# A change to a kernel

A Trainium2 kernel in raw Bass. Each change is traced through the code before it is run; then its result is given, and at the end why.

## The inputs

From the reference program:

~~~python
D_MODEL = 1024
BATCH = 1
SEQ = 128
DEPTH = 1
DEC_BATCH = 1
DEC_SEQ = 256
PAST_LEN = 128
GRID_W = 64
D_A = 1024
G_A = 8
CHUNK = 128
D_RNN = 1024
H_RNN = 8
BH_RNN = D_RNN // H_RNN
CONV_W = 4
RG_C = 8.0
N_EXPERTS = 16
EC_FACTOR = 2
D_FF = 2816
EPS = 1e-6
D_IN = 2 * D_A + 2 * D_RNN + 2 * D_MODEL
kernel_name = "hybrid_gmlp_rglru_ec_diffusion_step"
_drawn_inputs = setup_inputs
def setup_inputs(seed: int = 0) -> dict:
    key = jax.random.key(seed)
    ks = jax.random.split(key, 28)
    f32 = jnp.float32
    nrm = lambda k, shape, scale: jax.random.normal(k, shape, f32) * scale
    u_lam = jax.random.uniform(ks[20], (DEPTH, 2, D_RNN), f32, minval=0.9, maxval=0.999)
    s_lam = u_lam ** (1.0 / RG_C)
    return {
        "x_prompt": nrm(ks[0], (BATCH, SEQ, D_MODEL), 1.0),
        "x_sample": nrm(ks[1], (DEC_BATCH, DEC_SEQ, D_MODEL), 1.0),
        "state_rglru": nrm(ks[2], (DEC_BATCH, DEPTH, 2, D_RNN), 0.5),
        "c": nrm(ks[3], (DEC_BATCH, D_MODEL), 1.0),
        "c_ctx": nrm(ks[4], (D_MODEL,), 1.0),
        "w_ada": nrm(ks[5], (DEPTH, D_MODEL, 6 * D_MODEL), 0.5 * D_MODEL ** -0.5),
        "b_ada": nrm(ks[6], (DEPTH, 6 * D_MODEL), 0.02),
        "norm1_g": 1.0 + nrm(ks[7], (DEPTH, D_MODEL), 0.02),
        "norm2_g": 1.0 + nrm(ks[8], (DEPTH, D_MODEL), 0.02),
        "w_in": nrm(ks[9], (DEPTH, D_MODEL, D_IN), D_MODEL ** -0.5),
        "v_norm_g": 1.0 + nrm(ks[10], (DEPTH, D_A), 0.02),
        "w_spatial": nrm(ks[11], (DEPTH, G_A, CHUNK, CHUNK), CHUNK ** -0.5),
        "b_spatial": 1.0 + nrm(ks[12], (DEPTH, G_A, CHUNK), 0.02),
        "conv_w": nrm(ks[13], (DEPTH, CONV_W, D_RNN), CONV_W ** -0.5),
        "conv_b": nrm(ks[14], (DEPTH, D_RNN), 0.02),
        "rg_w_a": nrm(ks[15], (DEPTH, 2, H_RNN, BH_RNN, BH_RNN), BH_RNN ** -0.5),
        "rg_b_a": nrm(ks[16], (DEPTH, 2, D_RNN), 0.02),
        "rg_w_x": nrm(ks[17], (DEPTH, 2, H_RNN, BH_RNN, BH_RNN), BH_RNN ** -0.5),
        "rg_b_x": nrm(ks[18], (DEPTH, 2, D_RNN), 0.02),
        "rg_lambda": jnp.log(s_lam) - jnp.log1p(-s_lam),
        "w_br_a": nrm(ks[19], (DEPTH, D_A, D_MODEL), D_A ** -0.5),
        "w_br_b": nrm(ks[21], (DEPTH, D_RNN, D_MODEL), D_RNN ** -0.5),
        "w_out": nrm(ks[22], (DEPTH, D_MODEL, D_MODEL), D_MODEL ** -0.5),
        "w_router": nrm(ks[23], (DEPTH, D_MODEL, N_EXPERTS), D_MODEL ** -0.5),
        "w_gate_e": nrm(ks[24], (DEPTH, N_EXPERTS, D_MODEL, D_FF), D_MODEL ** -0.5),
        "w_up_e": nrm(ks[25], (DEPTH, N_EXPERTS, D_MODEL, D_FF), D_MODEL ** -0.5),
        "w_down_e": nrm(ks[26], (DEPTH, N_EXPERTS, D_FF, D_MODEL), D_FF ** -0.5),
        "final_norm_g": 1.0 + nrm(ks[27], (D_MODEL,), 0.02),
    }
def setup_inputs(seed=0):
    import zlib
    import numpy as np
    out = dict(_drawn_inputs(seed))
    spreads = {}
    factors = {'norm1_g': 5.637,
     'norm2_g': 8.0,
     'v_norm_g': 8.0,
     'b_spatial': 8.0,
     'rg_b_a': 8.0,
     'rg_b_x': 7.317,
     'final_norm_g': 3.126}
    for name, (base, spread) in spreads.items():
        noise = np.random.default_rng([zlib.crc32(name.encode()), seed]).standard_normal(out[name].shape)
        drawn = base * np.exp(spread * noise) if base else spread * noise
        out[name] = __import__('jax').numpy.asarray(drawn.astype(out[name].dtype))
    for name, factor in factors.items():
        out[name] = (out[name] * factor).astype(out[name].dtype)
    return out
~~~

## The kernel

This version passes the check below. Parts that the changes do not touch are left out, as marked.

~~~python
from contextlib import ExitStack
import concourse.bass as bass
from concourse import mybir
D = 1024
P = 128
KT = D // P
TILES = 3
NCTX, NLAT = 128, 256
NTOK = NCTX + NLAT
GRID_W = 64
NE = 16
PAIRS = NE // 2
D_FF = 2816
UW = 512
# ... lines 15 to 17 left out
SL = 32
# ... lines 19 to 21 left out
SLOTS = 9
SLOT_F = KT * UW
PH_SLOT0, PH_SLOTS = 5, 4
COLS, _at = {}, 0
for _name, _n in (("c", 2 * KT), ("norm1_g", KT), ("norm2_g", KT), ("b_ada", 6 * KT), ("v_norm_g", KT),
                  ("conv_w", CONV_W * KT), ("conv_b", KT), ("rg_b_a", 2 * KT), ("rg_b_x", 2 * KT),
                  ("rg_lambda", 2 * KT), ("state", 2 * KT)):
    COLS[_name] = (_at, _n)
# ... lines 30 to 43 stand in the diff
    WIDE[name] = len(_EVAC)
    _EVAC.extend(engines[i % len(engines)] for i in range(n))
_groups("hT", KT, "va")
# ... lines 47 to 55 stand in the diff
_groups("glB", KT, "a")
_groups("br_b", KT, "v")
_groups("out", 2 * TILES, "v")
_groups("h2T", KT, "va")
def emptied_by(engine, n):
    return sum(e == engine for e in _EVAC[:n])
# ... lines 62 to 66 left out
            PAIR_UNITS.append((_p, "down", _j - 1))
    PAIR_UNITS.append((_p, "down", NJ - 1))
# ... lines 69 to 75 stand in the diff
    F32, I32 = mybir.dt.float32, mybir.dt.int32
    ALU, ACT, AX = mybir.AluOpType, mybir.ActivationFunctionType, mybir.AxisListType
    ctx = ExitStack()
    with ctx:
        def sb(name, shape, dt=F32):
            return ctx.enter_context(nc.sbuf_tensor(name, shape, dt))
        def sem(name):
            return ctx.enter_context(nc.semaphore(name))
        ring = sb("ring", [P, SLOTS * SLOT_F])
        x = sb("x", [P, TILES, D])
        xh = sb("xh", [P, TILES, D])
        work = sb("work", [P, 6656])
        col = sb("col", [P, NCOLS])
        ident = sb("ident", [P, P])
        c32 = sb("c32", [P, KT, 32])
        selb = sb("selb", [P, 2, P])
        selg = sb("selg", [P, P])
        two_ones = sb("two_ones", [1, 32])
# ... lines 94 to 99 stand in the diff
        rstd = sb("rstd", [P, 4, TILES])
        half = sb("half", [P, 1])
        tiny = sb("tiny", [P, 1])
        ns = sb("ns", [P, 2, KT])
        wr = sb("wr", [P, KT, NE])
        iota_i = sb("iota_i", [P, SL], I32)
        iota = sb("iota", [P, SL])
        posm = sb("posm", [P, TILES, NE + 1])
        aff = sb("aff", [P, TILES, NE])
        smax = sb("smax", [P, 3, TILES])
        def part(tensor, at, n):
            return tensor[:, at:at + n]
        def chan(at):
            return part(ring, at, KT * NTOK).rearrange("p (k t) -> p k t", k=KT)
        W1 = KT * NTOK
        hT, xr, glA, xc, uT, grT = (chan(n * W1) for n in range(6))
        glB = xc
        vtok = part(ring, 2 * W1, TILES * D).rearrange("p (t d) -> p t d", t=TILES)
        merged = glA
        embt = part(ring, 2 * W1, 2 * D).rearrange("p (t d) -> p t d", t=2)
# ... lines 120 to 129 stand in the diff
        junk_f = xh[:, 1, :]
        def slot(s):
            return part(ring, s * SLOT_F, SLOT_F)
        def by_rows(s, width):
            return part(ring, s * SLOT_F, KT * width).rearrange("p (k n) -> p k n", k=KT)
        def by_ff(s, tiles):
            return part(ring, s * SLOT_F, tiles * D).rearrange("p (t n) -> p t n", t=tiles)
        HB = 2 * NTOK
        rbuf = [part(work, n * HB, HB).rearrange("p (d t) -> p d t", d=2) for n in range(2)]
# ... lines 139 to 144 stand in the diff
        lgT = work[0:NE, 3072:3072 + NTOK]
        affT = work[0:NE, 3456:3456 + NTOK]
        posT = work[0:NE, 3840:3840 + NTOK]
        onesT = work[0:NE, 4224:4224 + NTOK]
# ... lines 149 to 152 left out
        xgT = [part(work, UW * (1 + n), UW).rearrange("p (k s) -> p k s", k=KT) for n in range(2)]
        sgact = [part(work, UW * (3 + n), UW) for n in range(2)]
        actT = [part(work, 2560 + 256 * n, 256).rearrange("p (f s) -> p f s", f=4) for n in range(2)]
        o_pair = part(work, 3072, D)
        GT = part(work, 4096, 2 * P).rearrange("p (b t) -> p b t", b=2)
        S = [part(work, 5120 + 96 * n, 96).rearrange("p (t s) -> p t s", t=TILES) for n in range(2)]
# ... lines 159 to 164 stand in the diff
        consts = sem("consts")
        c32_ready = sem("c32_ready")
        link_v, link_p, link_a = sem("link_v"), sem("link_p"), sem("link_a")
        ms_ready, rstd_ready = sem("ms_ready"), sem("rstd_ready")
        xh_ready = sem("xh_ready")
        ada_mm, modp_ready, ada_out, mod_ready = sem("ada_mm"), sem("modp_ready"), sem("ada_out"), sem("mod_ready")
        wide_mm = sem("wide_mm")
        emptied = {"v": sem("emptied_v"), "a": sem("emptied_a")}
        lam_exp, lam_one, lam_ln, lam_ready = sem("lam_exp"), sem("lam_one"), sem("lam_ln"), sem("lam_ready")
        conv_done, tanh_done, om_ready, sqrt_done = sem("conv_done"), sem("tanh_done"), sem("om_ready"), sem("sqrt_done")
        gx_done, scan_done, yb_done = sem("gx_done"), sem("scan_done"), sem("yb_done")
        v_ready, ya_ready, merged_ready, x1_ready = sem("v_ready"), sem("ya_ready"), sem("merged_ready"), sem("x1_ready")
        ns_mm, ns_ready, out_done = sem("ns_mm"), sem("ns_ready"), sem("out_done")
        lg_mm, lg_ready, lg_tok, sub_ready, exp_ready = (sem(n) for n in ("lg_mm", "lg_ready", "lg_tok", "sub_ready", "exp_ready"))
        aff_ready, aff_mm, pos_ready, pos_mm = (sem(n) for n in ("aff_ready", "aff_mm", "pos_ready", "pos_mm"))
        s_ready, gather_mm, xg_ready, xgt_mm, xgt_ready = (sem(n) for n in ("s_ready", "gather_mm", "xg_ready", "xgt_mm", "xgt_ready"))
        xgt_scaled = sem("xgt_scaled")
        gu_mm, silu_done, act_done, actt_mm, actt_ready = (sem(n) for n in ("gu_mm", "silu_done", "act_done", "actt_mm", "actt_ready"))
        down_mm, o_ready, g_ready, gt_mm, gt_ready = (sem(n) for n in ("down_mm", "o_ready", "g_ready", "gt_mm", "gt_ready"))
        comb_mm, comb_added, y_ready = sem("comb_mm"), sem("comb_added"), sem("y_ready")
        def vcol(name, *shape):
            at, n = COLS[name]
# ... lines 187 to 194 left out
        def expert_loads(i, u):
            s = SLOT_ORDER[u % SLOTS]
            return s, 16 * (PH_LOADS[s] + u // SLOTS + 1) + i * (16 * (UPP // SLOTS))
        def phase_used(n):
# ... lines 199 to 216 stand in the diff
        block = ctx.enter_context(nc.Block())
        @block.sync
# ... lines 219 to 233 stand in the diff
                s, _ = expert_loads(i, u)
                if kind == "down":
                    dst = by_ff(s, w // P)
                    src = w_down[bass.ds(e, 1), f:f + w, :].rearrange("e (t p) n -> p (e t) n", p=P)
                else:
                    dst = by_rows(s, w)
                    src = (w_gate if kind == "gate" else w_up)[bass.ds(e, 1), :, f:f + w]
                    src = src.rearrange("e (k p) n -> p (e k) n", p=P)
                sp.dma_start(dst, src).then_inc(slot_in[s], 16)
            def used(kind, u):
# ... lines 244 to 258 stand in the diff
            def ahead(i, u):
                sp.wait_ge(*pair_used(i, u - SLOTS))
# ... lines 261 to 267 left out
            for t in range(TILES):
                sp.wait_ge(y_ready, t + 1)
                dst = y_prompt if t == 0 else y_sample[(t - 1) * P:t * P, :]
                sp.dma_start(dst, x[:, t, :]).then_inc(out_done, 16)
            sp.wait_ge(out_done, 16 * (TILES + 1))
        @block.gpsimd
        def _(pool):
            count = [0]
            def link(ins):
                count[0] += 1
                ins.then_inc(link_p, 1)
                pool.wait_ge(link_p, count[0])
# ... lines 280 to 297 left out
            def power(n):
                pool.wait_ge(ms_ready, n + 1)
                pool.tensor_tensor(rstd[:, n, :], ss[:, n, 0:TILES], half[:, 0:1].to_broadcast([P, TILES]),
                                   ALU.pow).then_inc(rstd_ready, 1)
            def gates_times_x(h):
                pool.wait_ge(emptied["a"], emptied_by("a", WIDE[f"rg{h}"] + 4))
# ... lines 304 to 307 left out
            def states_times_gr(h):
                pool.wait_ge(scan_done, h + 1)
                pool.wait_ge(emptied["a"], emptied_by("a", WIDE[f"gr{h}"] + 1))
# ... lines 311 to 313 left out
                pool.tensor_tensor(grT[:, h, :], grT[:, h, :], hs[:, 0, :], ALU.mult).then_inc(yb_done, 1)
# ... lines 315 to 320 left out
            for n in range(1, 4):
                power(n)
# ... lines 323 to 331 stand in the diff
            act.activation(c32[:, :, 0:2], vcol("c", KT, 2), ACT.Silu).then_inc(c32_ready, 1)
            act.wait_ge(lam_one, 1)
# ... lines 334 to 336 left out
            def take(n, out, src, func, **kw):
                act.wait_ge(wide_mm, n + 1)
                return act.activation(out, src, func, **kw).then_inc(emptied["a"], 1)
            def modulated(name, out, mod):
                for k in range(1, KT, 2):
                    n = WIDE[name] + k
                    act.wait_ge(wide_mm, n + 1)
                    for m, a, b in SETS:
                        ins = act.activation(out[:, k, a:b], bank[n % WIDE_BANKS][:, a:b], ACT.Identity,
                                             scale=mod[:, 0, k, m:m + 1], bias=mod[:, 1, k, m:m + 1])
                    ins.then_inc(emptied["a"], 1)
            act.wait_ge(mod_ready, 4)
            modulated("hT", hT, mod1)
# ... lines 350 to 355 stand in the diff
            def root(h):
                act.wait_ge(om_ready, h + 1)
                act.activation(om, om, ACT.Sqrt, bias=tiny[:, 0:1]).then_inc(sqrt_done, 1)
            act.wait_ge(lam_ready, 1)
# ... lines 360 to 365 stand in the diff
                n = WIDE[f"rg{b}"]
                for q in range(4):
                    d, buf, bias = q // 2, (rbuf, gibuf)[q % 2][b % 2], vcol(("rg_b_a", "rg_b_x")[q % 2], 2, KT)
                    take(n + q, buf[:, d, :], bank[(n + q) % WIDE_BANKS][:, 0:NTOK], ACT.Sigmoid,
                         bias=bias[:, d, b:b + 1])
                act.wait_ge(emptied["a"], emptied_by("a", n + 4))
# ... lines 372 to 374 left out
                if b >= 1:
                    root(b - 1)
# ... lines 377 to 388 stand in the diff
            act.wait_ge(wide_mm, WIDE["br_a"] + KT)
            act.dma_start(b_gates[:, 0:D], b_ada[:, 2 * D:3 * D]).then_inc(bg_in, 16)
            act.dma_start(b_gates[:, D:2 * D], b_ada[:, 5 * D:6 * D]).then_inc(bg_in, 16)
            act.wait_ge(gx_done, KT)
# ... lines 393 to 399 stand in the diff
            act.wait_ge(sub_ready, 1)
            act.activation(exl, exl, ACT.Exp).then_inc(exp_ready, 1)
# ... lines 402 to 407 left out
            act.wait_ge(gather_mm, NE + 1)
            act.dma_start(gfin, final_norm_g.to_broadcast([P, D])).then_inc(gf_in, 16)
        @block.vector
        def _(dve):
            count = [0]
            def link(ins):
                count[0] += 1
                ins.then_inc(link_v, 1)
                dve.wait_ge(link_v, count[0])
# ... lines 417 to 422 left out
            dve.tensor_scalar(lam[:, 2, :], lam[:, 1, :], 1.0, None, ALU.add).then_inc(lam_one, 1)
# ... lines 424 to 435 left out
            dve.wait_ge(emb_in, 16)
            dve.wait_ge(x_in, 32)
            link(dve.tensor_tensor(x[:, 1:3, :], x[:, 1:3, :], embt, ALU.add))
            def mean_square(n, sums=1):
                if sums == 2:
                    link(dve.tensor_tensor(ss[:, n, 0:TILES], ss[:, n, 0:TILES], ss[:, n, TILES:2 * TILES], ALU.add))
                dve.tensor_scalar(ss[:, n, 0:TILES], ss[:, n, 0:TILES], 1.0 / D, EPS, ALU.mult,
                                  ALU.add).then_inc(ms_ready, 1)
                dve.wait_ge(rstd_ready, n + 1)
# ... lines 445 to 447 left out
            def normed(n, out, src, signal):
                for t in range(TILES):
                    dve.tensor_scalar(out[:, t, :], src[:, t, :], rstd[:, n, t:t + 1], None,
                                      ALU.mult).then_inc(signal, 1)
            for t in range(TILES):
                squares(0, t, x[:, t, :], junk_x)
# ... lines 454 to 464 stand in the diff
                        dve.wait_ge(ada_out, base + m + 1)
                        if kind == 2:
                            dve.tensor_copy(g1b[:, m, hf * UW:(hf + 1) * UW], bank[5][:, :]).then_inc(mod_ready, 1)
                        else:
                            rows = slice(64 * hf, 64 * hf + 64)
                            dve.tensor_copy(g2s[rows, :], bank[5][rows, :]).then_inc(mod_ready, 1)
# ... lines 471 to 477 stand in the diff
                    dve.tensor_tensor(mod[:, 1, ks, :], got, bias, ALU.add).then_inc(mod_ready, 1)
                else:
                    link(dve.tensor_tensor(mod_raw[:, :, :], got, bias, ALU.add))
                    dve.scalar_tensor_tensor(out=mod[:, 0, ks, :], in0=mod_raw[:, :, :], scalar=1.0,
                                             in1=gain[:, ks].unsqueeze(2).to_broadcast([P, 4, 2]), op0=ALU.add,
                                             op1=ALU.mult).then_inc(mod_ready, 1)
            def modulated(name, out, mod):
                for k in range(0, KT, 2):
                    n = WIDE[name] + k
                    dve.wait_ge(wide_mm, n + 1)
# ... lines 488 to 490 left out
                    ins.then_inc(emptied["v"], 1)
            for u in ADA_FIRST:
                ada(u)
            dve.wait_ge(mod_ready, 4)
            modulated("hT", hT, mod1)
            for h in range(KT):
                dve.wait_ge(emptied["a"], emptied_by("a", WIDE["xr"] + h + 1))
                link(dve.tensor_scalar(xc[:, h, :], xr[:, h, :], cw[:, 2, h:h + 1], cb[:, h:h + 1], ALU.mult, ALU.add))
                for k in (0, 1, 3):
                    s = k - 2
                    for _, a, b in SETS:
                        lo, hi = max(a, a - s), min(b, b - s)
                        ins = dve.scalar_tensor_tensor(out=xc[:, h, lo:hi], in0=xr[:, h, lo + s:hi + s],
# ... lines 504 to 518 left out
            def scans(h):
# ... lines 520 to 522 left out
                if h >= 1:
                    dve.wait_ge(yb_done, h)
# ... lines 525 to 535 left out
            dve.wait_ge(emptied["a"], emptied_by("a", WIDE["v"] + 2 * TILES))
# ... lines 537 to 543 left out
            for g in range(KT):
                n = WIDE["spatial"] + g
                tmp = tmpc[:, g % 2, 0:NTOK]
                dve.wait_ge(wide_mm, n + 1)
                dve.scalar_tensor_tensor(out=three(tmp), in0=three(bank[n % WIDE_BANKS][:, 0:NTOK]),
                                         scalar=vcol("v_norm_g")[:, g:g + 1],
# ... lines 550 to 556 stand in the diff
                dve.wait_ge(wide_mm, n + 1)
# ... lines 558 to 564 stand in the diff
                tmp = tmpc[:, b % 2, 0:NTOK]
                dve.wait_ge(wide_mm, n + 1)
                dve.wait_ge(emptied["a"], emptied_by("a", WIDE["glB"] + b + 1))
                dve.tensor_tensor(tmp, glB[:, b, :], bank[n % WIDE_BANKS][:, 0:NTOK],
                                  ALU.mult).then_inc(emptied["v"], 1)
                dve.wait_ge(emptied["v"], emptied_by("v", n + 1))
                dve.tensor_tensor(merged[:, b, :], glA[:, b, :], tmp, ALU.add).then_inc(merged_ready, 1)
            for g in range(2 * TILES):
                n, t, hf = WIDE["out"] + g, g % TILES, g // TILES
                hs_ = slice(hf * UW, (hf + 1) * UW)
                dve.wait_ge(wide_mm, n + 1)
                dve.tensor_tensor(tmpo[:, g % 2, :], g1b[:, min(t, 1), hs_], bank[n % WIDE_BANKS][:, :],
                                  ALU.mult).then_inc(emptied["v"], 1)
                dve.wait_ge(emptied["v"], emptied_by("v", n + 1))
                dve.tensor_tensor(x[:, t, hs_], x[:, t, hs_], tmpo[:, g % 2, :], ALU.add).then_inc(x1_ready, 1)
            dve.wait_ge(x1_ready, 2 * TILES)
            for t in range(TILES):
                squares(2, t, x[:, t, :], junk_x)
            mean_square(2)
# ... lines 584 to 595 stand in the diff
            dve.wait_ge(exp_ready, 1)
            link(dve.tensor_reduce(smax[:, 1, :], exl, AX.X, ALU.add))
            link(dve.reciprocal(smax[:, 2, :], smax[:, 1, :]))
            dve.tensor_tensor(aff[:, :, :], exl, smax[:, 2, :].unsqueeze(2).to_broadcast([P, TILES, NE]),
# ... lines 600 to 606 stand in the diff
                    link(dve.max(top8[:, r, :], affT[:, a:b]))
                    link(dve.match_replace(out=affT[:, a:b], in_to_replace=top8[:, r, :], in_values=affT[:, a:b],
                                           imm_value=-1.0))
                    r += 1
            link(dve.tensor_scalar(maskT, affT, -1.0, None, ALU.is_equal))
            for _, a, b in SETS:
                last = dve.tensor_tensor_scan(posT[:, a:b], onesT[:, a:b], maskT[:, a:b], 0.0, ALU.mult, ALU.add)
# ... lines 614 to 620 stand in the diff
                                  ALU.is_equal).then_inc(s_ready, 1)
            def gathered():
                dve.tensor_copy(xg, bank[6][:, :]).then_inc(xg_ready, 1)
            def modulate(par, n):
                for m, rows in ((1, slice(0, SL)), (0, slice(SL, 2 * SL))):
                    got = bank[7][:, :].rearrange("p (b h s) -> p h b s", b=4, h=2)[:, :, :, rows]
# ... lines 627 to 637 left out
            def add_combined(c, n):
                t, hf = c // 2, c % 2
                dve.wait_ge(comb_mm, n + 1)
                hs_ = slice(hf * UW, (hf + 1) * UW)
                dve.tensor_tensor(x[:, t, hs_], x[:, t, hs_], comb_bank(c)[:, :], ALU.add).then_inc(comb_added, 1)
            def copy_act_t(n, j):
                dve.wait_ge(actt_mm, n + 3)
                dve.wait_ge(down_mm, n + 1)
                tiles = FCH[j][1] // P
# ... lines 647 to 656 stand in the diff
                                               (gt_mm, 1), (comb_added, 1))):
                dve.memset(lam[:, 0, n:n + 1], 0.0).then_inc(freed, uses)
            with dve.Fori(0, PAIRS) as i:
                for p in range(2):
# ... lines 661 to 697 left out
                    for q, row in enumerate((32 * p, 64 + 32 * p, 32 * p, 64 + 32 * p)):
                        src, hf = slice(32 * q, 32 * q + 32), q // 2
# ... lines 700 to 713 left out
        def _(pe):
            def unit_in(kind, u):
                n = UNIT_AT[kind, u]
                s = phase_slot(n)
                pe.wait_ge(slot_in[s], 16 * (n // PH_SLOTS + 1))
                return s
            def wide(n):
                if n >= WIDE_BANKS:
                    e = _EVAC[n - WIDE_BANKS]
                    pe.wait_ge(emptied[e], emptied_by(e, n - WIDE_BANKS + 1))
                return bank[n % WIDE_BANKS]
            def all_emptied(n):
                for e in "va":
                    pe.wait_ge(emptied[e], emptied_by(e, n))
            def transposed(name):
                for k in range(KT):
                    to = wide(WIDE[name] + k)
                    for t in range(TILES):
                        ins = pe.transpose(to[:, t * P:(t + 1) * P], xh[:, t, k * P:(k + 1) * P], ident[:, :])
                    ins.then_inc(wide_mm, 1)
            def channel_major(kind, u, src, name):
                s = unit_in(kind, u)
                w = by_rows(s, UW)
                for b in range(4):
                    channel_block(w, b, src, WIDE[name] + 4 * (u % 2) + b)
            def channel_block(w, b, src, n):
                to = wide(n)
                for k in range(KT):
                    ins = pe.matmul(to[:, 0:NTOK], w[:, k, b * P:(b + 1) * P], src[:, k, :],
                                    start=(k == 0), stop=(k == KT - 1))
                ins.then_inc(wide_mm, 1)
            def token_major(kind, u, src, name):
                s = unit_in(kind, u)
                w = by_rows(s, UW)
                for t in range(TILES):
                    n = WIDE[name] + TILES * (u % 2) + t
                    to = wide(n)
# ... lines 751 to 753 left out
                    ins.then_inc(wide_mm, 1)
            def ada_rows(u):
                q, gate = ADA_AT[u], u // 2 in (2, 5)
                s = unit_in("ada", u)
                w = by_rows(s, UW)
                if q >= 2:
                    pe.wait_ge(modp_ready, q - 1)
                to = bank[6 + q % 2]
                for k in range(KT):
                    j = k % 4
                    ins = pe.matmul(to[32 * j:32 * j + 32, :], c32[:, k, :], w[:, k, :], start=(k < 4),
                                    stop=(k >= 4 and not (gate and j == 0)))
                if gate:
                    at = (0 if u // 2 == 2 else D) + (u % 2) * UW
                    ins = pe.matmul(to[0:32, :], two_ones[:, :], b_gates[:, at:at + UW], start=False, stop=True)
                ins.then_inc(ada_mm, 1)
            def ada_sums(u):
                q, kind = ADA_AT[u], u // 2
                pe.wait_ge(modp_ready, q + 1)
                rows = modp[:, q % 2, :]
                if kind in (2, 5):
                    for m in range(2 if kind == 2 else 1):
                        pe.wait_ge(mod_ready, outs_before(q) + m)
                        pe.matmul(bank[5][:, :], selb[:, m, :] if kind == 2 else selg[:, :], rows, start=True,
                                  stop=True).then_inc(ada_out, 1)
# ... lines 779 to 786 stand in the diff
                    if a == units[0]:
                        ada_rows(a)
                    if b is not None:
                        ada_rows(b)
                    ada_sums(a)
            pe.wait_ge(consts, 1)
            pe.wait_ge(c32_ready, 1)
            ada(ADA_FIRST)
            pe.wait_ge(xh_ready, TILES)
            transposed("hT")
# ... lines 797 to 817 stand in the diff
                n = WIDE["spatial"] + g
                to = wide(n)
# ... lines 820 to 822 left out
                ins.then_inc(wide_mm, 1)
            channel_major("in", 8, hT, "glA")
            channel_major("in", 9, hT, "glA")
            pe.wait_ge(ya_ready, KT)
            channel_major("br_a", 0, uT, "br_a")
            channel_major("br_a", 1, uT, "br_a")
# ... lines 829 to 863 stand in the diff
                    for hf in range(2):
                        at = 64 * hf + (SL if t == 0 else 0)
                        ins = pe.matmul(bank[6][at:at + SL, :], S[par][:, t, :], xh[:, t, hf * UW:(hf + 1) * UW],
# ... lines 867 to 872 left out
            def combine(c):
                t, hf = c // 2, c % 2
                rows = slice(64, 128) if t == 0 else slice(0, 64)
                pe.matmul(comb_bank(c)[:, :], GT[rows, 1 if t == 2 else 0, :], o_pair[rows, hf * UW:(hf + 1) * UW],
                          start=True, stop=True).then_inc(comb_mm, 1)
            def gate_up(i, p, j):
# ... lines 879 to 881 left out
                for kind in ("gate", "up"):
                    s, loads = expert_loads(i, PAIR_AT[p, kind, j])
                    pe.wait_ge(slot_in[s], loads)
# ... lines 885 to 901 left out
            def down(i, p, j):
# ... lines 903 to 906 left out
                pe.wait_ge(slot_in[s], loads)
# ... lines 908 to 910 left out
                for f in range(tiles):
                    for q in range(2):
                        ins = pe.matmul(bank[4 + p][64 * q:64 * q + 64, :], actT[j % 2][:, f, :],
                                        w[:, f, q * UW:(q + 1) * UW], start=(j == 0 and f == 0),
# ... lines 915 to 923 stand in the diff
                    for j in range(NJ):
                        gate_up(i, p, j)
# ... lines 926 to 946 left out
                        if p == 1 and j == 3:
                            pe.wait_ge(g_ready, i * 2 + 2)
                            pe.transpose(bank[6][:, 0:P], G[:, 0:2, :, :].rearrange("p b e s -> p (b e s)"), ident[:, :])
                            pe.transpose(bank[6][0:64, P:2 * P], G[:, 2, :, :].rearrange("p e s -> p (e s)"),
                                         ident[:, :]).then_inc(gt_mm, 1)
# ... lines 952 to 956 left out
            pe.wait_ge(o_ready, NE + 2)
            pe.wait_ge(xgt_ready, NE + 1)
# ... lines 959 to 979 left out
        norm1_g, norm2_g, b_ada, v_norm_g, conv_w, conv_b, rg_b_a, rg_b_x, rg_lambda, state_rglru)], axis=1)
# ... lines 981 to 1002 left out
~~~

## The check

Each version is built for the chip and then run in the instruction-level simulator with its race detector on. The run must end, and the outputs must be finite and agree with the reference within bounds. A version can fail by a data race, a semaphore race, a deadlock, NaN or inf, wrong values, a read of memory that it has not written, or a refusal by the build. The simulator fills memory that was never written with NaN and refuses most reads of bytes that still belong to an earlier tile.

## Change 1, to the kernel above

~~~diff
--- before.py
+++ after.py
@@ -30,14 +30,16 @@
     _at += _n
 NCOLS = _at
 ADA_FIRST = [2, 3, 0, 1]
-ADA_LATER = [4, 5, 6, 7, 8, 9, 10, 11]
-PHASE_UNITS = ([("ada", u) for u in ADA_FIRST] + [("in", 4), ("in", 5), ("rg", 0), ("in", 6), ("in", 7),
-               ("in", 2), ("in", 3), ("in", 0), ("in", 1), ("in", 8), ("in", 9), ("br_a", 0), ("br_a", 1),
-               ("in", 10), ("in", 11)] + [("ada", u) for u in ADA_LATER]
-               + [("br_b", 0), ("br_b", 1), ("out", 0), ("out", 1)])
+ADA_GATE1, ADA_SCALE2, ADA_SHIFT2, ADA_GATE2 = [4, 5], [8, 9], [6, 7], [10, 11]
+ADA_ORDER = ADA_FIRST + ADA_GATE1 + ADA_SCALE2 + ADA_SHIFT2 + ADA_GATE2
+def _units(kind, *us):
+    return [(kind, u) for u in us]
+PHASE_UNITS = (_units("ada", *ADA_FIRST) + _units("in", 4, 5, 6, 0, 7, 1, 2, 3, 8, 9) + _units("br_a", 0, 1)
+               + _units("in", 10, 11) + _units("ada", *ADA_GATE1, *ADA_SCALE2) + _units("br_b", 0, 1)
+               + _units("out", 0, 1) + _units("ada", *ADA_SHIFT2, *ADA_GATE2))
 NPH = len(PHASE_UNITS)
 UNIT_AT = {u: n for n, u in enumerate(PHASE_UNITS)}
-ADA_AT = {u: n for n, u in enumerate(ADA_FIRST + ADA_LATER)}
+ADA_AT = {u: n for n, u in enumerate(ADA_ORDER)}
 WIDE_BANKS = 5
 WIDE, _EVAC = {}, []
 def _groups(name, n, engines):
@@ -47,9 +49,9 @@
 _groups("xr", KT, "a")
 for _b in range(KT):
     _groups(f"gr{_b}", 1, "a")
+    _groups(f"u{_b}", 1, "a")
     _groups(f"rg{_b}", 4, "a")
 _groups("v", 2 * TILES, "a")
-_groups("u", KT, "a")
 _groups("spatial", KT, "v")
 _groups("glA", KT, "a")
 _groups("br_a", KT, "v")
@@ -69,7 +71,8 @@
 UPP = len(PAIR_UNITS)
 assert UPP % SLOTS == 0
 PAIR_AT = {u: n for n, u in enumerate(PAIR_UNITS)}
-SLOT_ORDER = [0, 8, 5, 3, 4, 6, 7, 1, 2]
+FREED = [PH_SLOT0 + n % PH_SLOTS for n in range(NPH - PH_SLOTS, NPH)]
+SLOT_ORDER = [0, 3, 4, 1, 2, FREED[0], FREED[1], FREED[2], FREED[3]]
 PH_LOADS = [sum(PH_SLOT0 + n % PH_SLOTS == s for n in range(NPH)) for s in range(SLOTS)]
 def build(nc, x_prompt, x_sample, emb, cols, w_ada, b_ada, w_in, w_spatial_t, b_spatial, rg_w, w_br_a,
           w_br_b, w_out, w_router, w_gate, w_up, w_down, final_norm_g, y_prompt, y_sample, new_state):
@@ -94,6 +97,7 @@
         mod1 = sb("mod1", [P, 2, KT, 2])
         mod2 = sb("mod2", [P, 2, KT, 2])
         mod_raw = sb("mod_raw", [P, 4, 2])
+        mod_sum = sb("mod_sum", [P, 4, 2])
         negsp = sb("negsp", [P, 2, KT])
         lam = sb("lam", [P, 4, 2 * KT])
         ss = sb("ss", [P, 4, 2 * TILES])
@@ -120,10 +124,10 @@
         g1b = part(ring, SLOT_F, 2 * D).rearrange("p (m d) -> p m d", m=2)
         b_gates = ring[0:1, 4 * W1:4 * W1 + 2 * D]
         spare = 6 * W1
-        modp = part(ring, spare, 2 * UW).rearrange("p (b n) -> p b n", b=2)
-        tmpc = part(ring, spare + 2 * UW, 2 * UW).rearrange("p (b n) -> p b n", b=2)
+        tmpc = part(ring, spare, 2 * UW).rearrange("p (b n) -> p b n", b=2)
         junk_v = part(ring, spare + 2 * UW, 2 * UW)
         assert spare + 4 * UW == PH_SLOT0 * SLOT_F
+        rgw = [part(ring, 2 * W1 + n * D, D) for n in range(3)] + [xh[:, 2, :]]
         wsp = part(xh[:, :, :].rearrange("p t d -> p (t d)"), 0, D).rearrange("p (g q) -> p g q", g=KT)
         bsp = part(xh[:, :, :].rearrange("p t d -> p (t d)"), D, D).rearrange("p (g q) -> p g q", g=KT)
         gfin = xh[:, 0, :]
@@ -139,6 +143,7 @@
         gibuf = [part(work, (2 + n) * HB, HB).rearrange("p (d t) -> p d t", d=2) for n in range(2)]
         qb, ab, om, hs = (part(work, (4 + n) * HB, HB).rearrange("p (d t) -> p d t", d=2) for n in range(4))
         junk_x = part(work, 4 * HB, D)
+        modp = part(work, 4 * HB + D, 2 * UW).rearrange("p (b n) -> p b n", b=2)
         tmpo = part(work, 4 * HB, 2 * UW).rearrange("p (b n) -> p b n", b=2)
         g2s = part(work, 6144, UW)
         h2T = part(work, 0, KT * NTOK).rearrange("p (k t) -> p k t", k=KT)
@@ -159,6 +164,7 @@
         G = part(work, 5312, 192).rearrange("p (b e s) -> p b e s", b=3, e=2)
         ns_t = work[0:2 * KT, 5504:5504 + P]
         bank = [ctx.enter_context(nc.psum_tensor(f"bank{n}", [P, 512], F32)) for n in range(8)]
+        rg_in = sem("rg_in")
         x_in, emb_in, col_in, wr_in = sem("x_in"), sem("emb_in"), sem("col_in"), sem("wr_in")
         sp_in, bg_in, gf_in = sem("sp_in"), sem("bg_in"), sem("gf_in")
         slot_in = [sem(f"slot_in{s}") for s in range(SLOTS)]
@@ -199,18 +205,16 @@
             kind, u = PHASE_UNITS[n]
             if kind == "ada":
                 return ada_mm, ADA_AT[u] + 1
-            if kind == "rg":
-                return wide_mm, WIDE[f"rg{KT - 1}"] + 4
-            if kind == "in" and u in (6, 7):
-                return wide_mm, WIDE[f"gr{4 * (u - 6) + 3}"] + 1
-            name = {4: "xr", 5: "xr", 2: "v", 3: "v", 0: "u", 1: "u", 8: "glA", 9: "glA", 10: "glB", 11: "glB"}[u] \
+            if kind == "in" and u in (0, 1, 6, 7):
+                return wide_mm, WIDE[f"{'gr' if u >= 6 else 'u'}{4 * (u % 2) + 3}"] + 1
+            name = {4: "xr", 5: "xr", 2: "v", 3: "v", 8: "glA", 9: "glA", 10: "glB", 11: "glB"}[u] \
                 if kind == "in" else kind
             return wide_mm, WIDE[name] + (TILES if name in ("v", "out") else KT // 2) * (u % 2 + 1)
         def pair_used(i, u):
             p, kind, j = PAIR_UNITS[u]
             return (down_mm, i * (2 * NJ) + (NJ * p + j + 3)) if kind == "down" else (gu_mm, i * (2 * NJ) + (NJ * p + j + 1))
         def outs_before(q):
-            return sum(2 if u // 2 == 2 else 1 for u in (ADA_FIRST + ADA_LATER)[:q])
+            return sum(2 if u // 2 == 2 else 1 for u in ADA_ORDER[:q])
         def comb_bank(c):
             return bank[6 + c % 2]
         SETS = ((0, 0, NCTX), (1, NCTX, NTOK))
@@ -219,15 +223,15 @@
         def _(sp):
             sources = {
                 "ada": w_ada, "in": w_in, "br_a": w_br_a, "br_b": w_br_b, "out": w_out}
+            sp.dma_start(x[:, 0, :], x_prompt).then_inc(x_in, 16)
+            sp.dma_start(x[:, 1:3, :], x_sample.rearrange("(t p) d -> p t d", p=P)).then_inc(x_in, 16)
+            sp.dma_start(embt, emb.rearrange("(t p) d -> p t d", p=P)).then_inc(emb_in, 16)
             for n, (kind, u) in enumerate(PHASE_UNITS):
                 if n >= PH_SLOTS:
                     sp.wait_ge(*phase_used(n - PH_SLOTS))
                 s = phase_slot(n)
-                if kind == "rg":
-                    sp.dma_start(slot(s), rg_w).then_inc(slot_in[s], 16)
-                else:
-                    src = sources[kind].rearrange("(k p) n -> p k n", p=P)[:, :, u * UW:(u + 1) * UW]
-                    sp.dma_start(by_rows(s, UW), src).then_inc(slot_in[s], 16)
+                src = sources[kind].rearrange("(k p) n -> p k n", p=P)[:, :, u * UW:(u + 1) * UW]
+                sp.dma_start(by_rows(s, UW), src).then_inc(slot_in[s], 16)
             def load(i, u, e):
                 _, kind, j = PAIR_UNITS[u]
                 f, w = FCH[j]
@@ -244,15 +248,11 @@
                 return phase_used(UNIT_AT[kind, u])
             dead = [
                 used("in", 11),
-                used("br_b", 0),
-                used("br_b", 1),
                 used("br_b", 1),
                 (merged_ready, KT),
-                used("out", 0),
-                used("out", 1),
                 (emptied["v"], emptied_by("v", WIDE["out"] + 2 * TILES)),
                 used("out", 1),
-            ]
+            ] + [phase_used(n) for n in range(NPH - PH_SLOTS, NPH)]
             for n in range(SLOTS):
                 sp.wait_ge(*dead[n])
                 load(0, n, PAIR_UNITS[n][0])
@@ -323,9 +323,6 @@
         @block.scalar
         def _(act):
             act.dma_start(col[:, :], cols).then_inc(col_in, 16)
-            act.dma_start(x[:, 0, :], x_prompt).then_inc(x_in, 16)
-            act.dma_start(x[:, 1:3, :], x_sample.rearrange("(t p) d -> p t d", p=P)).then_inc(x_in, 16)
-            act.dma_start(embt, emb.rearrange("(t p) d -> p t d", p=P)).then_inc(emb_in, 16)
             act.dma_start(wr[:, :, :], w_router.rearrange("p (k e) -> p k e", k=KT)).then_inc(wr_in, 16)
             act.wait_ge(col_in, 16)
             act.wait_ge(link_p, 1)
@@ -350,6 +347,8 @@
             act.wait_ge(wide_mm, WIDE["hT"] + KT)
             act.dma_start(wsp, w_spatial_t.rearrange("q (g p) -> q g p", g=KT)).then_inc(sp_in, 16)
             act.dma_start(bsp, b_spatial.to_broadcast([P, D]).rearrange("q (g p) -> q g p", g=KT)).then_inc(sp_in, 16)
+            for n in range(4):
+                act.dma_start(rgw[n], rg_w[:, n * D:(n + 1) * D]).then_inc(rg_in, 16)
             for b in range(KT):
                 n = WIDE["xr"] + b
                 take(n, xr[:, b, :], bank[n % WIDE_BANKS][:, 0:NTOK], ACT.Copy)
@@ -360,6 +359,8 @@
             for b in range(KT):
                 n = WIDE[f"gr{b}"]
                 take(n, grT[:, b, :], bank[n % WIDE_BANKS][:, 0:NTOK], ACT.Gelu_apprx_tanh)
+                n = WIDE[f"u{b}"]
+                take(n, uT[:, b, :], bank[n % WIDE_BANKS][:, 0:NTOK], ACT.Gelu_apprx_tanh)
                 if b >= 2:
                     act.wait_ge(scan_done, b - 1)
                     act.wait_ge(gx_done, b - 1)
@@ -377,12 +378,7 @@
             root(KT - 1)
             for g in range(2 * TILES):
                 n, t, hf = WIDE["v"] + g, g % TILES, g // TILES
-                if g == 0:
-                    act.wait_ge(rstd_ready, 1)
                 take(n, vtok[:, t, hf * UW:(hf + 1) * UW], bank[n % WIDE_BANKS][:, :], ACT.Gelu_apprx_tanh)
-            for b in range(KT):
-                n = WIDE["u"] + b
-                take(n, uT[:, b, :], bank[n % WIDE_BANKS][:, 0:NTOK], ACT.Gelu_apprx_tanh)
             for b in range(KT):
                 n = WIDE["glA"] + b
                 take(n, glA[:, b, :], bank[n % WIDE_BANKS][:, 0:NTOK], ACT.Sigmoid)
@@ -393,7 +389,7 @@
             for b in range(KT):
                 n = WIDE["glB"] + b
                 take(n, glB[:, b, :], bank[n % WIDE_BANKS][:, 0:NTOK], ACT.Sigmoid)
-            act.wait_ge(mod_ready, 4 + 8)
+            act.wait_ge(mod_ready, outs_before(10))
             act.wait_ge(ns_ready, 1)
             act.dma_start(new_state, ns_t).then_inc(out_done, 16)
             modulated("h2T", h2T, mod2)
@@ -454,11 +450,16 @@
             mean_square(0)
             normed(0, xh, x, xh_ready)
             def ada(u):
-                q, kind, hf = ADA_AT[u], u // 2, u % 2
+                ada_rows(u)
+                ada_result(u)
+            def ada_rows(u):
+                q = ADA_AT[u]
                 dve.wait_ge(ada_mm, q + 1)
                 if q >= 2:
                     dve.wait_ge(ada_out, outs_before(q - 1))
                 dve.tensor_copy(modp[:, q % 2, :], bank[6 + q % 2][:, :]).then_inc(modp_ready, 1)
+            def ada_result(u):
+                q, kind, hf = ADA_AT[u], u // 2, u % 2
                 base = outs_before(q)
                 if kind in (2, 5):
                     for m in range(2 if kind == 2 else 1):
@@ -471,7 +472,9 @@
                     return
                 dve.wait_ge(ada_out, base + 1)
                 ks = slice(4 * hf, 4 * hf + 4)
-                got = bank[5][:, 0:8].rearrange("p (k m) -> p k m", m=2)
+                rows = bank[5][:, :].rearrange("p (k j c) -> p k c j", k=4, j=4)[:, :, 0:2, :]
+                got = mod_sum[:, :, :]
+                link(dve.tensor_reduce(got, rows, AX.X, ALU.add))
                 bias = vcol("b_ada", 6, KT)[:, kind, ks].unsqueeze(2).to_broadcast([P, 4, 2])
                 mod, gain = (mod1, vcol("norm1_g")) if kind < 2 else (mod2, vcol("norm2_g"))
                 if kind in (0, 3):
@@ -550,7 +553,7 @@
                                          in1=bsp[:, g, :].unsqueeze(1).to_broadcast([P, TILES, P]),
                                          op0=ALU.mult, op1=ALU.add).then_inc(emptied["v"], 1)
                 dve.wait_ge(emptied["v"], emptied_by("v", n + 1))
-                dve.wait_ge(emptied["a"], emptied_by("a", WIDE["u"] + g + 1))
+                dve.wait_ge(emptied["a"], emptied_by("a", WIDE[f"u{g}"] + 1))
                 dve.tensor_tensor(uT[:, g, :], uT[:, g, :], tmp, ALU.mult).then_inc(ya_ready, 1)
             for b in range(KT):
                 n = WIDE["br_a"] + b
@@ -558,7 +561,7 @@
                 dve.wait_ge(emptied["a"], emptied_by("a", WIDE["glA"] + b + 1))
                 dve.tensor_tensor(glA[:, b, :], glA[:, b, :], bank[n % WIDE_BANKS][:, 0:NTOK],
                                   ALU.mult).then_inc(emptied["v"], 1)
-            for u in ADA_LATER:
+            for u in ADA_GATE1 + ADA_SCALE2:
                 ada(u)
             for b in range(KT):
                 n = WIDE["br_b"] + b
@@ -584,12 +587,14 @@
             normed(2, xh, x, xh_ready)
             dve.wait_ge(ns_mm, 1)
             dve.tensor_copy(ns_t, bank[5][0:2 * KT, 0:P]).then_inc(ns_ready, 1)
-            dve.wait_ge(mod_ready, 4 + 10)
+            for u in ADA_SHIFT2:
+                ada(u)
+            dve.wait_ge(mod_ready, outs_before(10))
             modulated("h2T", h2T, mod2)
             dve.wait_ge(lg_mm, 1)
-            dve.tensor_copy(lgT, bank[5][0:NE, 0:NTOK]).then_inc(lg_ready, 1)
+            dve.tensor_copy(lgT, bank[0][0:NE, 0:NTOK]).then_inc(lg_ready, 1)
             dve.wait_ge(lg_tok, 1)
-            lg = bank[6][:, 0:TILES * NE].rearrange("p (t e) -> p t e", t=TILES)
+            lg = bank[1][:, 0:TILES * NE].rearrange("p (t e) -> p t e", t=TILES)
             link(dve.tensor_reduce(smax[:, 0, :], lg, AX.X, ALU.max))
             dve.tensor_tensor(exl, lg, smax[:, 0, :].unsqueeze(2).to_broadcast([P, TILES, NE]),
                               ALU.subtract).then_inc(sub_ready, 1)
@@ -600,7 +605,7 @@
                               ALU.mult).then_inc(aff_ready, 1)
             dve.memset(onesT, 1.0)
             dve.wait_ge(aff_mm, 1)
-            link(dve.tensor_copy(affT, bank[7][0:NE, 0:NTOK]))
+            link(dve.tensor_copy(affT, bank[2][0:NE, 0:NTOK]))
             r = 0
             for (_, a, b), cap in zip(SETS, (CAP_CTX, CAP_LAT)):
                 for _ in range(cap // 8):
@@ -614,7 +619,7 @@
             link(last)
             dve.tensor_tensor(posT, posT, maskT, ALU.mult).then_inc(pos_ready, 1)
             dve.wait_ge(pos_mm, 1)
-            link(dve.tensor_copy(posm[:, :, 0:NE], bank[6][:, 0:TILES * NE].rearrange("p (t e) -> p t e", t=TILES)))
+            link(dve.tensor_copy(posm[:, :, 0:NE], bank[1][:, 0:TILES * NE].rearrange("p (t e) -> p t e", t=TILES)))
             def choose(e, par):
                 dve.tensor_tensor(S[par], iota[:, :].unsqueeze(1).to_broadcast([P, TILES, SL]),
                                   posm[:, :, bass.ds(e, 1)].to_broadcast([P, TILES, SL]),
@@ -647,10 +652,14 @@
                 got = bank[2 + j % 2][:, 0:P * tiles].rearrange("p (f h s) -> p f h s", f=tiles, h=2)
                 dve.tensor_copy(actT[j % 2][:, 0:tiles, :], got[:, :, 1, :]).then_inc(actt_ready, 1)
             choose(0, 0)
+            for u in ADA_GATE2:
+                ada_rows(u)
             dve.wait_ge(gather_mm, 1)
             gathered()
             dve.wait_ge(xgt_mm, 1)
             modulate(0, 1)
+            for u in ADA_GATE2:
+                ada_result(u)
             dve.memset(o_pair, 0.0).then_inc(o_ready, 2)
             dve.memset(GT, 0.0).then_inc(gt_ready, 1)
             for n, (freed, uses) in enumerate(((act_done, 2), (actt_mm, 2), (actt_ready, 2), (down_mm, 2),
@@ -779,8 +788,7 @@
                     return
                 pe.wait_ge(mod_ready, outs_before(q))
                 for b in range(4):
-                    ins = pe.matmul(bank[5][:, 2 * b:2 * b + 2], rows[:, b * P:(b + 1) * P], selb[:, :, 0],
-                                    start=True, stop=True)
+                    ins = pe.transpose(bank[5][:, b * P:(b + 1) * P], rows[:, b * P:(b + 1) * P], ident[:, :])
                 ins.then_inc(ada_out, 1)
             def ada(units):
                 for a, b in zip(units, units[1:] + [None]):
@@ -797,21 +805,20 @@
             all_emptied(WIDE["hT"] + KT)
             channel_major("in", 4, hT, "xr")
             channel_major("in", 5, hT, "xr")
-            s_rg = unit_in("rg", 0)
-            rgw = slot(s_rg).rearrange("p (q d h j) -> p q d h j", q=2, d=2, h=KT)
+            pe.wait_ge(rg_in, 64)
             for b in range(KT):
-                w = by_rows(unit_in("in", 6 + b // 4), UW)
-                channel_block(w, b % 4, hT, WIDE[f"gr{b}"])
+                for name, u in (("gr", 6), ("u", 0)):
+                    w = by_rows(unit_in("in", u + b // 4), UW)
+                    channel_block(w, b % 4, hT, WIDE[f"{name}{b}"])
                 pe.wait_ge(conv_done, b + 1)
                 for q in range(4):
                     n = WIDE[f"rg{b}"] + q
                     to = wide(n)
-                    pe.matmul(to[:, 0:NTOK], rgw[:, q % 2, q // 2, b, :], xc[:, b, :], start=True,
+                    at = rgw[2 * (q % 2) + q // 2]
+                    pe.matmul(to[:, 0:NTOK], at[:, b * P:(b + 1) * P], xc[:, b, :], start=True,
                               stop=True).then_inc(wide_mm, 1)
             token_major("in", 2, hT, "v")
             token_major("in", 3, hT, "v")
-            channel_major("in", 0, hT, "u")
-            channel_major("in", 1, hT, "u")
             pe.wait_ge(v_ready, TILES)
             pe.wait_ge(sp_in, 32)
             for g in range(KT):
@@ -829,35 +836,38 @@
             channel_major("in", 10, hT, "glB")
             channel_major("in", 11, hT, "glB")
             pe.wait_ge(bg_in, 32)
-            ada(ADA_LATER)
+            ada(ADA_GATE1 + ADA_SCALE2)
             pe.wait_ge(yb_done, KT)
             channel_major("br_b", 0, grT, "br_b")
             channel_major("br_b", 1, grT, "br_b")
             pe.wait_ge(merged_ready, KT)
             token_major("out", 0, merged, "out")
             token_major("out", 1, merged, "out")
-            pe.wait_ge(mod_ready, outs_before(12))
+            pe.wait_ge(mod_ready, outs_before(8))
             pe.transpose(bank[5][0:2 * KT, 0:P], ns[:, :, :].rearrange("p d k -> p (d k)"), ident[:, :])\
                 .then_inc(ns_mm, 1)
+            pe.wait_ge(ns_ready, 1)
+            ada(ADA_SHIFT2)
             pe.wait_ge(xh_ready, 2 * TILES)
             transposed("h2T")
             pe.wait_ge(wr_in, 16)
             all_emptied(WIDE["h2T"] + KT)
-            pe.wait_ge(ns_ready, 1)
             for k in range(KT):
-                ins = pe.matmul(bank[5][0:NE, 0:NTOK], wr[:, k, :], h2T[:, k, :], start=(k == 0), stop=(k == KT - 1))
+                ins = pe.matmul(bank[0][0:NE, 0:NTOK], wr[:, k, :], h2T[:, k, :], start=(k == 0), stop=(k == KT - 1))
             ins.then_inc(lg_mm, 1)
             pe.wait_ge(lg_ready, 1)
             for t in range(TILES):
-                ins = pe.transpose(bank[6][:, t * NE:(t + 1) * NE], lgT[:, t * P:(t + 1) * P], ident[0:NE, 0:NE])
+                ins = pe.transpose(bank[1][:, t * NE:(t + 1) * NE], lgT[:, t * P:(t + 1) * P], ident[0:NE, 0:NE])
             ins.then_inc(lg_tok, 1)
             pe.wait_ge(aff_ready, 1)
             for t in range(TILES):
-                ins = pe.transpose(bank[7][0:NE, t * P:(t + 1) * P], aff[:, t, :], ident[:, :])
+                ins = pe.transpose(bank[2][0:NE, t * P:(t + 1) * P], aff[:, t, :], ident[:, :])
             ins.then_inc(aff_mm, 1)
+            for u in ADA_GATE2:
+                ada_rows(u)
             pe.wait_ge(pos_ready, 1)
             for t in range(TILES):
-                ins = pe.transpose(bank[6][:, t * NE:(t + 1) * NE], posT[:, t * P:(t + 1) * P], ident[0:NE, 0:NE])
+                ins = pe.transpose(bank[1][:, t * NE:(t + 1) * NE], posT[:, t * P:(t + 1) * P], ident[0:NE, 0:NE])
             ins.then_inc(pos_mm, 1)
             def gather(par):
                 for t in (1, 0, 2):
@@ -915,9 +925,12 @@
                                         stop=(j == NJ - 1 and f == tiles - 1))
                 ins.then_inc(down_mm, 1)
             pe.wait_ge(s_ready, 1)
+            pe.wait_ge(modp_ready, len(ADA_ORDER))
             gather(0)
             pe.wait_ge(xg_ready, 1)
             gathered_t()
+            for u in ADA_GATE2:
+                ada_sums(u)
             with pe.Fori(0, PAIRS) as i:
                 for p in range(2):
                     e = i * 2 + p
~~~

### Trace

1. The diff, in order.
   - Constants: `ADA_LATER` is split into gate1, scale2, shift2, gate2; `PHASE_UNITS` is reordered, "rg" dropped; "u" groups interleave with "gr" and "rg"; `SLOT_ORDER` is new, using `FREED`.
   - Buffers: `mod_sum` added; `modp` moves from the ring to `work`; `tmpc` moves to `spare`; `rgw` lies over 2*W1 and `xh[:, 2, :]`; semaphore `rg_in` added.
   - `phase_used`, `outs_before`: new order.
   - SP: x and emb loads move here; the rg load goes; `dead` is rewritten.
   - Scalar: the moved loads go; `rgw` DMAs, "u" takes after "gr", `mod_ready` wait through `outs_before(10)`; the `rstd_ready` wait in the v loop goes.
   - Vector: `ada` split into rows and result; reduce of bank 5; shift2 after ns; gate2 after `choose`; router banks 0, 1, 2.
   - PE: transposes in `ada_sums`; gr/u order; `ada` calls moved; gate2 rows after `aff_mm`, sums after `gathered_t`.

2. Unit order. Units 0-3 are ada first, 4-13 "in", 14-15 br_a, 16-17 in 10/11, 18-21 gate1 and scale2, 22-23 br_b, 24-25 out, 26-27 shift2, 28-29 gate2; NPH = 30. `ADA_ORDER` has 2,3,0,1,4,5,8,9,6,7,10,11. `FREED` = 5+26%4, ... = 7, 8, 5, 6, so `SLOT_ORDER` = 0,3,4,1,2,7,8,5,6, a permutation of nine. `dead[5..8]` is `phase_used(26..29)`, on the same four slots. The counts agree.

3. `outs_before`. Positions 0-3 give 4 outs, gate1 gives 2 each, so outs_before(6) = 8, (8) = 10, (10) = 12, (12) = 14. The scalar and vector waits on outs_before(10) = 12 before `modulated("h2T")` cover shift2. PE's `mod_ready` >= 10 before the ns transpose into bank 5 covers the read of scale2's last result. Then `ns_ready` orders that bank before shift2. Closed.

4. Transposed `ada_sums`. Each of four 128-column blocks of bank 5 receives `modp` transposed: column 128k + 32j + c. The view "p (k j c) -> p k c j" with c in 0:2 sums j over the last axis into [P,4,2]. The partials for j = 0..3 fill all 128 rows of `modp`. VectorE reads one PSUM operand; `link` orders `mod_sum` before its use. 512 fp32 fill one bank. Legal.

5. `rgw`. W1 = 3072, so three pieces cover 6144..9216, formerly `embt`. Could the DMA overtake the emb add? It waits `wide_mm` >= hT+KT; those transposes need `xh_ready`, which follows the add on x. The same wait frees `xh[:, 2, :]`. PE waits `rg_in` >= 64 = 4*16. `vtok` overwrites 6144.. only after a `wide_mm` count past every rg matmul. `wsp` and `bsp` end at column 2048 of xh. No clash.

6. `modp` in `work`. HB = 768, so it lies at 4096..5120, over `ab` (3840..4608) and `om` (4608..5376). In the first phase PE reads it before `mod_ready` lets the channel work begin. For gate1 the vector stream is past scans and br_a. In the late stage `posT` (3840..4224) and `onesT` (4224..4608) overlap it. The gate2 copy follows `pos_mm`, so PE has finished reading `posT`, and the scan over `onesT` was linked. GT's memset (4096..4352) follows `ada_result`, which waits for both `ada_out` increments. The left-out `maskT` line may matter but its last reader precedes `pos_ready`. Closed.

7. Banks 6 and 7 for gate2. PE's `ada_rows` uses bank 6+q%2 with q = 10, 11. It waits `modp_ready` >= 9 and 10; those copies are done. The later gather into bank 6 now waits `modp_ready` >= 12. The router moved to banks 0-2, emptied by `all_emptied`. Closed.

8. Operands of the gate rows. For u = 10, u//2 = 5, so PE runs `pe.matmul(to[0:32, :], two_ones[:, :], b_gates[:, at:at + UW], ...)` with `at` = 1024; for u = 11, 1536. `b_gates = ring[0:1, 4 * W1:4 * W1 + 2 * D]` is ring row 0, columns 12288..14336, so these reads are 13312..13824 and 13824..14336. The writer is the scalar DMA after br_a, and `pe.wait_ge(bg_in, 32)` precedes the first use. Does that data survive until gate2 rows, now after `aff_mm`?

9. Who next writes 12288..14336? Slot 3 is 3*4096 = 12288..16384, which covers this range. `SLOT_ORDER[1]` = 3, and `dead[1]` is `used("br_b", 1)`, i.e. `wide_mm` at br_b + 8. SP reaches it after its phase loop, whose last trip (n = 29) waits `phase_used(25)`, the out-1 matmuls. SP then finds `dead[0]` and `dead[1]` met and issues `load(0, 1, ...)` into slot 3. The second pair unit appears to be the first "up" piece (its list line is left out); a 512-wide one fills all 4096 columns, row 0 included.

10. Is PE's gate2 read ordered before that load? `dead[1]` names br_b only, which PE issues before out, ns, shift2, h2T, logits, two router transposes and then `ada_rows(10)`. The units that would show completion, `phase_used(28)` and (29), stand in `dead[7]` and `dead[8]`, behind the slot 3 load. Is the load ordered before the read instead? PE's wait on `slot_in[3]` comes only inside the later Fori. Nothing joins them either way. Before the change all gate rows preceded br_b on PE, so the same `dead` entry covered them; the move broke that. The Trainium skill's DMA page says the completion semaphore is what orders a DMA against a dependent access, and here no wait does so.

11. Other slots. Slot 4 (16384..20480: grT's tail, tmpc, junk_v) waits `merged_ready` KT. Slot 1 (g1b) waits the out evacuations. Slot 2 (8192..12288) waits out 1. Slot 0 (hT and xr's head) waits in 11. These hold; only slot 3 has a later reader.

12. Forecast. The slot 3 load and the gate2 bias matmuls touch the same bytes with no ordering on any schedule. In practice the weights would often replace `b_ada`'s gate2 bias, giving wrong values too, but with the race detector on the unordered pair is met first. The expected failure is a data race on `ring`, row 0, columns 13312..14336.

Verdict before the run: it fails with a data race (chance of passing: 4 in 100).

### Result

The version failed with a data race.

~~~text
RaceCondition: Single-core race (core 0)
READ(ring) without proper synchronization with prior op WRITE(ring) that updates slot_in3 to 16, but this READ only waited on slot_in3 >= 0. The prior op is SDMA packets on HWDGE queue of SP (qSPDynamicHW) engines 0,1,2,3,4,5,6,7,8,9,10,11,12,13,14,15 (#34 on engine 0).
Prior Instruction I-114 :  SP DMACopy wait:S[wide_mm]>=110 out=[dt.float32@ring_set+12288:[[36864, 128], [512, 8], [1, 512]]] in=[dt.float32@in_w_up_set:[[2816, 128], [360448, 8], [1, 512]]] queue=qSPDynamicHW mode=Copy oob_is_err=True cce_op=AluOpType.bypass single_packet=False ant_dge_precooked=True  update:S[slot_in3]+=16
Current Instruction I-2722 :  PE Matmult out=[dt.float32@bank6_set:[[512, 32], [1, 512]]] in=[dt.float32@ring_set+13312:[[36864, 1], [1, 512]], dt.float32@two_ones_set:[[32, 1], [1, 32]]] start_tensor_calc=False stop_tensor_calc=True tile_size=(32, 32) tile_position=(0, 0)  update:S[ada_mm]++1
~~~

## Trying a fix

Steps 8 to 10 already found this fault: I-114 is the `SLOT_ORDER[1]` load into `ring` from column 12288 on `wide_mm` >= 110, and I-2722 reads `b_gates` at 13312. The repair makes slot 3 wait for `ada_mm` >= 12, and places it last so the other eight loads keep their earlier waits.

~~~diff
--- before.py
+++ after.py
@@ -73,5 +73,5 @@
 PAIR_AT = {u: n for n, u in enumerate(PAIR_UNITS)}
 FREED = [PH_SLOT0 + n % PH_SLOTS for n in range(NPH - PH_SLOTS, NPH)]
-SLOT_ORDER = [0, 3, 4, 1, 2, FREED[0], FREED[1], FREED[2], FREED[3]]
+SLOT_ORDER = [0, 4, 1, 2, FREED[0], FREED[1], FREED[2], FREED[3], 3]
 PH_LOADS = [sum(PH_SLOT0 + n % PH_SLOTS == s for n in range(NPH)) for s in range(SLOTS)]
 def build(nc, x_prompt, x_sample, emb, cols, w_ada, b_ada, w_in, w_spatial_t, b_spatial, rg_w, w_br_a,
@@ -249,9 +249,8 @@
             dead = [
                 used("in", 11),
-                used("br_b", 1),
                 (merged_ready, KT),
                 (emptied["v"], emptied_by("v", WIDE["out"] + 2 * TILES)),
                 used("out", 1),
-            ] + [phase_used(n) for n in range(NPH - PH_SLOTS, NPH)]
+            ] + [phase_used(n) for n in range(NPH - PH_SLOTS, NPH)] + [used("ada", 11)]
             for n in range(SLOTS):
                 sp.wait_ge(*dead[n])
~~~

The slot 3 load now follows `ada_mm` >= 12, raised by the last matmul that reads `b_gates`. Both lists still have nine entries in matching order, and `PH_LOADS` goes by slot, so the load counts hold. PE reaches the gate2 rows before it waits for any expert load, so no cycle arises. The risk is a left-out line tied to the old slot order, or a second race in the late `modp` or bank 5 stage; neither looks likely. Chance of passing: 85 in 100.

The patched version passed the check.

The run confirms that the slot 3 load no longer races with the gate2 bias reads and that no later fault stops the check; a chip was not tried. The patch cures the fault, since the load must follow those reads wherever the row shares slot 3. It gives up that load's overlap with the steps before the gate2 rows. Moving the load last was not tested alone, but `phase_used(29)`, the entry before it, already is the wait for `ada_mm` >= 12. A gate2 bias row outside the ring would also order nothing wrongly, if SBUF has room for it.

## Why change 1 failed

The rule is from the code and the message: a slot's release must follow its last reader. In the first kernel `ada(ADA_LATER)` preceded br_b on PE, so br_b's count also covered the gate bias reads.

A chip would be harmed: nothing orders the DMA against the matmul; by the Trainium skill's DMA page any semaphore wait of a DMA happens on the issuing sequencer, and SP waits there for no gate2 read before this load. Likely, expert weights are added as gate bias, giving finite wrong values (not run).

The trace in hindsight. The forecast was right. Steps 8 to 10 decided it, and they hold. Step 5 is loose in one place: `embt` filled only 6144..8192, so the third `rgw` piece (8192..9216) did not lie over it; the ordering it argues still holds.

Step 9 rested on a left-out list for the second pair unit ("appears to be the first "up" piece"); the message settles it with `w_up`, eight rows of 512 columns. Step 6 could not place `maskT`, whose line is left out, but closed it by order: its last printed reader is the instruction that raises `pos_ready`, and the gate2 copy follows `pos_mm`. The wrong bias values forecast in step 12 were not seen, since the race ended the run. No second fault was named, and the patched version passed.

To carry over. When a computation is moved later on an engine, list every operand it still reads and check that the release of each shared slot is ordered after that new last read, by its own count or by that of something which still follows it.
